# A change to a kernel

A Trainium2 kernel in raw Bass. Each change is traced through the code before it is run; then its result is given, and at the end why.

## The inputs

From the reference program:

~~~python
D_MODEL = 1024
BATCH = 1
SEQ = 512
DEPTH = 1
DEC_BATCH = 8
DEC_SEQ = 16
PAST_LEN = 512
CHUNK = 64
MIX_WIDTH = D_MODEL
HEAD_DIM = 64
ATT_WIDTH = D_MODEL // 2
ATT_HEADS = ATT_WIDTH // HEAD_DIM
CONV_CH = MIX_WIDTH - ATT_WIDTH
CONV_WIDTH = 31
IN_COLS = 3 * ATT_WIDTH + 2 * CONV_CH
Q_BLOCK = 128
PEER_HEADS = 8
PEER_KEY_DIM = 256
PEER_HALF = PEER_KEY_DIM // 2
N_KEYS = 128
N_EXPERTS = N_KEYS * N_KEYS
PEER_TOPK = 16
PEER_TOKEN_BLOCK = 256
EPS = 1e-6
kernel_name = "hybrid_stickbreak_conformer_peer_stream_step"
_drawn_inputs = setup_inputs
def setup_inputs(seed: int = 0) -> dict:
    key = jax.random.key(seed)
    ks = jax.random.split(key, 20)
    f32 = jnp.float32
    nrm = lambda k, shape, s: jax.random.normal(k, shape, f32) * s
    return {
        "x_prompt": nrm(ks[0], (BATCH, SEQ, D_MODEL), 1.0),
        "x_sample": nrm(ks[1], (DEC_BATCH, DEC_SEQ, D_MODEL), 1.0),
        "cache_k": nrm(ks[2], (DEPTH, DEC_BATCH, ATT_HEADS, PAST_LEN, HEAD_DIM), 1.0),
        "cache_v": nrm(ks[3], (DEPTH, DEC_BATCH, ATT_HEADS, PAST_LEN, HEAD_DIM), 1.0),
        "state_conv": nrm(ks[4], (DEPTH, DEC_BATCH, CONV_WIDTH - 1, CONV_CH), 0.5),
        "norm1_g": 1.0 + nrm(ks[5], (DEPTH, D_MODEL), 0.02),
        "w_in": nrm(ks[6], (DEPTH, D_MODEL, IN_COLS), D_MODEL ** -0.5),
        "q_norm_g": 1.0 + nrm(ks[7], (DEPTH, HEAD_DIM), 0.02),
        "k_norm_g": 1.0 + nrm(ks[8], (DEPTH, HEAD_DIM), 0.02),
        "conv_w": nrm(ks[9], (DEPTH, CONV_WIDTH, CONV_CH), CONV_WIDTH ** -0.5),
        "conv_b": nrm(ks[10], (DEPTH, CONV_CH), 0.01),
        "conv_ln_g": 1.0 + nrm(ks[11], (DEPTH, CONV_CH), 0.02),
        "conv_ln_b": nrm(ks[12], (DEPTH, CONV_CH), 0.01),
        "w_out": nrm(ks[13], (DEPTH, MIX_WIDTH, D_MODEL), MIX_WIDTH ** -0.5),
        "norm2_g": 1.0 + nrm(ks[14], (DEPTH, D_MODEL), 0.02),
        "peer_wq": nrm(ks[15], (DEPTH, D_MODEL, PEER_HEADS * PEER_KEY_DIM), D_MODEL ** -0.5),
        "peer_keys": nrm(ks[16], (DEPTH, 2, N_KEYS, PEER_HALF), PEER_HALF ** -0.5),
        "peer_u": nrm(ks[17], (DEPTH, N_EXPERTS, D_MODEL), D_MODEL ** -0.5),
        "peer_v": nrm(ks[18], (DEPTH, N_EXPERTS, D_MODEL), 0.5),
    }
def setup_inputs(seed=0):
    import zlib
    import numpy as np
    out = dict(_drawn_inputs(seed))
    spreads = {}
    factors = {'q_norm_g': 10.691,
     'k_norm_g': 8.655,
     'conv_b': 2.738,
     'conv_ln_b': 11.359,
     'conv_ln_g': 2.724,
     'norm2_g': 2.699}
    for name, (base, spread) in spreads.items():
        noise = np.random.default_rng([zlib.crc32(name.encode()), seed]).standard_normal(out[name].shape)
        drawn = base * np.exp(spread * noise) if base else spread * noise
        out[name] = __import__('jax').numpy.asarray(drawn.astype(out[name].dtype))
    for name, factor in factors.items():
        out[name] = (out[name] * factor).astype(out[name].dtype)
    return out
~~~

## The kernel

This version passes the check below. Parts that the changes do not touch are left out, as marked.

~~~python
from contextlib import ExitStack
import concourse.bass as bass
from concourse import mybir
F32 = mybir.dt.float32
BF16 = mybir.dt.bfloat16
U32 = mybir.dt.uint32
ALU = mybir.AluOpType
ACT = mybir.ActivationFunctionType
AX_X = mybir.AxisListType.X
P = 128
D = 1024
DC = D // P
SEQ = 512
DEC_B, DEC_T = 8, 16
PAST = 512
HEADS, HD = 8, 64
AW = HEADS * HD
CC = AW // P
# ... lines 19 to 21 left out
KR = PAST // P
# ... lines 23 to 30 left out
NT = 1 + SEQ // P
PASSES = [[0, 1], [2, 3, 4]]
TMAX = max(len(t) for t in PASSES) * P
GATE, CONVA, KEY, VAL, QRY = 4, 3, 1, 2, 0
BLOCKS = (GATE, CONVA, KEY, VAL, QRY)
TURNED = (CONVA, KEY, QRY)
# ... lines 37 to 42 stand in the diff
    for p, tiles in enumerate(PASSES):
        n0 = p * WPP
        if p == 0:
            items += [("wload", 0), ("wload", 1)]
        items += [("norm", p, u) for u in tiles] + [("fence", "norm", p)]
        body = []
        for j, blk in enumerate(BLOCKS):
            body += [("proj", p, blk, u) for u in tiles]
# ... lines 51 to 64 stand in the diff
        out, done = [], 0
        for i, it in enumerate(body):
            out.append(it)
# ... lines 68 to 91 left out
    for it, cost in zip(items[start:], costs):
# ... lines 93 to 120 left out
    for it in items:
        if it[0] not in ("dots", "add", "ycopy"):
# ... lines 123 to 129 left out
def trunk(nc, x_prompt, x_sample, cache_k, cache_v, state_conv, norm1_g, w_in, q_norm_g, k_norm_g,
# ... lines 131 to 135 left out
    for it in items:
# ... lines 137 to 144 left out
        return sum(1 for it in of[:upto] if it[2] in blocks)
    ctx = ExitStack()
    with ctx:
        def sb(name, shape, dt=F32):
            return ctx.enter_context(nc.sbuf_tensor(name, shape, dt))
        def sem(name):
            return ctx.enter_context(nc.semaphore(name))
# ... lines 152 to 154 left out
        kT = sb("kT", [P, CC, NT * P])
        v_sb = sb("v_sb", [P, NT, AW])
        q_or_top = sb("q_or_top", [P, CC * TMAX])
        hT = sb("hT", [P, DC, TMAX])
        mixT = sb("mixT", [P, DC, TMAX])
        wbuf = sb("wbuf", [P, 2, DC, 512])
        convP = sb("convP", [P, CC, HIST + SEQ])
        work = sb("work", [P, 4096])
        g2_bc = sb("g2_bc", [P, D])
        diag = sb("diag", [P, 2, GRP, P])
        ident = sb("ident", [P, P])
        neg_ident = sb("neg_ident", [P, P])
        neg_from = sb("neg_from", [P, P])
        neg_after = sb("neg_after", [P, P])
        neg_ones = sb("neg_ones", [P, P])
        mean_ones = sb("mean_ones", [P, P])
        ident_b = sb("ident_b", [P, P], BF16)
        masks = sb("masks", [P, 2 * P], BF16)
        keysT = sb("keysT", [P, 2, NKEY])
        NPR = DC + 3 * CC + 1
        par = sb("par", [P, NPR])
# ... lines 176 to 191 left out
        qT = q_or_top[:, :].rearrange("p (c t) -> p c t", c=CC)
# ... lines 193 to 195 left out
        uflat = u_rows[:, :, :, :].rearrange("p a g d -> p (a g d)")
        vflat = v_rows[:, :, :, :].rearrange("p a g d -> p (a g d)")
        vc = vflat.rearrange("p (s b h r d) -> p s b h r d", s=2, b=DEC_B, h=2, r=KR)
# ... lines 199 to 204 stand in the diff
        key_rows = uflat[:, o + 1664:o + 1920].rearrange("p (a d) -> p a d", a=2)
        kc = tok_rows[:, :, :].rearrange("p a d -> p (a d)").rearrange(
            "p (b r h d) -> p b r h d", b=DEC_B, h=2, r=KR)
        xs = work[:, 0:2 * D].rearrange("p (a d) -> p a d", a=2)
        h2s = work[:, 2 * D:4 * D].rearrange("p (a d) -> p a d", a=2)
        sig = work[:, 0:1536].rearrange("p (a d) -> p a d", a=3)
        raw = work[:, 1536:2560].rearrange("p (a d) -> p a d", a=2)
        sqr = work[:, 2560:3072]
        tsrc = work[:, 3072:4096].rearrange("p (a d) -> p a d", a=2)
# ... lines 214 to 219 stand in the diff
        rest = work[:, 2 * TMAX:2 * TMAX + 3 * P].rearrange("p (a t) -> p a t", a=3)
        cand = work[:, 0:2048].rearrange("p (h c) -> p h c", h=PH)
        eq = work[:, 2048:4096].rearrange("p (j a) -> p j a", a=PK)
# ... lines 223 to 233 left out
        ps = ctx.enter_context(nc.psum_tensor("ps", [P, 4096], F32))
        def bank(b, n=1):
            return ps[:, 512 * b:512 * (b + n)]
# ... lines 237 to 246 left out
        setup_tr = sem("setup_tr")
# ... lines 248 to 260 left out
        head_rstd = sem("head_rstd")
        turn_src = sem("turn_src")
        turn_mm = sem("turn_mm")
# ... lines 264 to 275 stand in the diff
        att_w = sem("att_w")
        att_o = sem("att_o")
        att_ev = sem("att_ev")
# ... lines 279 to 317 left out
        def last(kind, p, of=None):
# ... lines 319 to 321 left out
        for n, it in enumerate(turned):
# ... lines 323 to 329 left out
        def fence(eng, stage, p):
            if stage == "norm":
                eng.wait_ge(norm_ev, 2 * last("norm", p))
                eng.wait_ge(norm_rstd, 2 * last("norm", p))
            if stage == "proj":
                n = last("proj", p)
                nt = last(None, p, turned)
                eng.wait_ge(proj_read_act, count(projs, n, (GATE, KEY, VAL, QRY)))
# ... lines 338 to 345 left out
            if stage == "att":
                eng.wait_ge(att_ev, last("att", p))
# ... lines 348 to 361 left out
        def wait_stored(eng, sems, n):
            eng.wait_ge(sems[(n - 1) % 2], 16 * ((n + 1) // 2))
        def wslot(n):
# ... lines 365 to 370 stand in the diff
        @block.sync
        def _(sp):
            def load_params():
                r = 0
                for src, n in ((norm1_g, DC), (conv_b, CC), (conv_ln_g, CC), (conv_ln_b, CC)):
                    sp.dma_start(par_rows[r:r + n, :], src[0].rearrange("(c p) -> c p", p=P)).then_inc(params_in, 16)
                    r += n
                for i in range(2):
                    sp.dma_start(par_rows[r:r + 1, HD * i:HD * i + HD], q_norm_g).then_inc(params_in, 16)
                sp.dma_start(tap_rows[0:TAPS, :], conv_w[0]).then_inc(params_in, 16)
                sp.dma_start(key_rows, peer_keys[0].rearrange("a n d -> n a d")).then_inc(params_in, 16)
                sp.dma_start(kg_bc[:, :], k_norm_g.to_broadcast([P, HD])).then_inc(params_in, 16)
            def load_late_params():
# ... lines 384 to 386 left out
                sp.dma_start(g2_bc[:, :], norm2_g.to_broadcast([P, D])).then_inc(hist_in, 16)
                sp.dma_start(conv_sample[0, :, 0:HIST - DEC_T, :],
                             state_conv[0, :, DEC_T:HIST, :]).then_inc(hist_in, 16)
# ... lines 390 to 399 left out
            def load_w(n):
# ... lines 401 to 412 left out
                if j < 5:
                    b = BLOCKS[j]
                    src = w_in[0][:, 512 * b:512 * b + 512]
                elif j < 7:
                    src = w_out[0][:, 512 * (j - 5):512 * (j - 5) + 512]
                else:
                    src = peer_wq[0][:, 512 * (j - 7):512 * (j - 7) + 512]
                sp.dma_start(wslot(n), src.rearrange("(c p) n -> p c n", p=P)).then_inc(w_in_slot[n % 2], 16)
            def store_proj(it):
                _, p, blk, u = it
                if blk == VAL:
                    sp.wait_ge(proj_read_act, count(projs, nth(it), (GATE, KEY, VAL, QRY)))
                    if u == 0:
                        for b in range(DEC_B):
                            sp.dma_start(v_sample[0, b].rearrange("h t d -> t h d"),
                                         v_sb[DEC_T * b:DEC_T * b + DEC_T, 0, :].rearrange(
                                             "p (h d) -> p h d", h=HEADS)).then_inc(v_out, 16)
                    else:
                        sp.dma_start(v_prompt[0, 0, :, (u - 1) * P:u * P, :].rearrange("h t d -> t h d"),
                                     v_sb[:, u, :].rearrange("p (h d) -> p h d", h=HEADS)).then_inc(v_out, 16)
                if blk in TURNED:
# ... lines 434 to 437 left out
                    src = tsrc[:, n % 2, :]
                    if blk == KEY and u == 0:
                        for b in range(DEC_B):
                            sp.dma_start(k_sample[0, b].rearrange("h t d -> t h d"),
                                         src[DEC_T * b:DEC_T * b + DEC_T, :].rearrange(
                                             "p (h d) -> p h d", h=HEADS)).then_inc(turn_out[n % 2], 16)
                    elif blk == KEY:
                        sp.dma_start(k_prompt[0, 0, :, (u - 1) * P:u * P, :].rearrange("h t d -> t h d"),
                                     src.rearrange("p (h d) -> p h d", h=HEADS)).then_inc(turn_out[n % 2], 16)
                    elif u == 0:
                        for b in range(DEC_B):
                            sp.dma_start(conv_sample[0, b, HIST - DEC_T:HIST, :],
                                         src[DEC_T * b:DEC_T * b + DEC_T, :]).then_inc(turn_out[n % 2], 16)
                    else:
                        sp.dma_start(conv_prompt[0, 0], src[P - HIST:P, :]).then_inc(turn_out[n % 2], 16)
            def load_cache(c, what):
                for b in range(DEC_B):
                    if what == "k":
                        if c >= 1:
                            sp.wait_ge(kturn_mm, DEC_B * (c - 1) + b + 1)
                        for h in range(2):
                            sp.dma_start(kc[:, b, :, h, :],
                                         cache_k[0, b, 2 * c + h].rearrange("(p r) d -> p r d", r=KR)
# ... lines 461 to 467 stand in the diff
            def store_out(it):
                n, u = nth(it), it[2]
                sp.wait_ge(out_add, n)
# ... lines 471 to 473 left out
            def load_peer_rows(t):
# ... lines 475 to 477 left out
                else:
                    sp.wait_ge(kturn_mm, DEC_B * (HEADS // 2))
# ... lines 480 to 488 left out
            for i, it in enumerate(items):
# ... lines 490 to 503 left out
                elif kind == "projend" and it[1] == 0:
                    load_cache(0, "v")
                    load_cache(1, "v")
                elif kind == "kturn":
                    c, b = it[1:]
# ... lines 509 to 518 stand in the diff
                    if it[2] == PASSES[it[1]][0]:
                        load_x(it)
                        load_x(("out", it[1], PASSES[it[1]][1]))
                    elif it[2] != PASSES[it[1]][1]:
# ... lines 523 to 531 left out
            sp.wait_ge(v_out, 16 * (DEC_B + NT - 1))
# ... lines 533 to 535 left out
        def _(pool):
# ... lines 537 to 576 left out
            for t in range(NT):
                pool.wait_ge(pick_done, nth(("pick", slot_in_pass[t][0], t)))
                first = 1 if t == 0 else 0
# ... lines 580 to 586 left out
        def _(pe):
            def setup():
# ... lines 589 to 596 left out
                ins.then_inc(setup_tr, 1)
            def history():
                pe.wait_ge(hist_in, 16 * 3)
                for a in range(2):
# ... lines 601 to 605 left out
                    ins.then_inc(setup_tr, 1)
            def norm(it):
# ... lines 608 to 616 left out
            def proj(it):
                _, p, blk, u = it
                n = nth(it)
                ts = slot_in_pass[u][1]
                wn = p * WPP + BLOCKS.index(blk)
                wait_weights(pe, wn)
                if n >= 5:
# ... lines 624 to 626 left out
                    else:
                        pe.wait_ge(proj_read_act, count(projs, n - 4, (GATE, KEY, VAL, QRY)))
# ... lines 629 to 633 left out
            def turn(it):
# ... lines 635 to 638 left out
                for c in range(CC):
                    ins = pe.transpose(bank(4 + n % 2)[:, c * P:(c + 1) * P], tsrc[:, n % 2, c * P:(c + 1) * P],
                                       ident[:, :])
                ins.then_inc(turn_mm, 1)
            def kturn(it):
                _, c, b = it
                n = nth(it)
                pe.wait_ge(kc_in[b], 32 * (c + 1))
                if n >= 3:
                    pe.wait_ge(kturn_ev_act if (n - 3) % 2 == 0 else kturn_ev_dve, (n - 3) // 2 + 1)
# ... lines 649 to 680 stand in the diff
                        z = bank(zb + min(kb, 2))
                        o = 2 * P if kb == 3 else 0
                        if kb >= 1:
                            pe.matmul(z[:, o:o + P], ident_b[:, :], masks[:, P:2 * P], start=(kb < 3), stop=False,
                                      skip_group_check=True)
                        if kb in (1, 2):
                            pe.matmul(z[:, P:TMAX - q0], kT[rows, c, (kb + 1) * P:(kb + 2) * P],
                                      qT[rows, c, q0 + P:TMAX], start=False, stop=False, skip_group_check=True)
                            ins = pe.matmul(z[:, 0:P], kT[rows, c, (kb + 1) * P:(kb + 2) * P],
                                            qT[rows, c, q0:q0 + P], start=False, stop=False, skip_group_check=True)
                        else:
                            ins = pe.matmul(z[:, o:o + TMAX - q0], kT[rows, c, (kb + 1) * P:(kb + 2) * P],
                                            qT[rows, c, q0:TMAX], start=(kb == 0), stop=False,
# ... lines 694 to 714 stand in the diff
                        if kb <= 1:
                            return ls[:, kb, q0:TMAX]
                        if kb == 2:
                            return ls[:, 2, q0 - P:2 * P]
                        return ls[:, 2, 2 * P:3 * P]
                    for kb in range(4):
                        q0 = max(kb - 1, 0) * P
                        z = bank(zb + min(kb, 2))
                        base = (2 * P if kb == 3 else 0) - q0
                        for j in range(kb, 4):
                            qj = max(j - 1, 0) * P
                            ins = pe.matmul(z[:, base + qj:base + TMAX], (neg_from if j == kb else neg_ones)[:, :],
# ... lines 727 to 733 stand in the diff
                lo = HD * (h % 2)
# ... lines 735 to 750 stand in the diff
                        q0 = max(kb - 1, 0) * P
                        w = (ws[:, kb, :] if kb <= 1 else ws[:, 2, 0:2 * P] if kb == 2 else ws[:, 2, 2 * P:3 * P])
                        ins = pe.matmul(orow[:, q0:TMAX], v_sb[:, kb + 1, head], w, start=(kb == 0), stop=(kb == 3),
                                        skip_group_check=True)
                ins.then_inc(att_o, 1)
# ... lines 756 to 768 left out
            def out_mms(it, half):
                _, p, u = it
                ts = slot_in_pass[u][1]
                wn = p * WPP + 5 + half
                wait_weights(pe, wn)
# ... lines 774 to 784 left out
            def query(p, m):
                n = UNITS * p + m + 1
                t = len(PASSES[p]) * P
                wn = p * WPP + 7 + m // 4
                wait_weights(pe, wn)
# ... lines 790 to 815 left out
            def seed(t):
# ... lines 817 to 819 left out
                for j in range(2):
                    ins = pe.matmul(y_ps[:, 512 * j:512 * j + 512], ident[:, :],
                                    tok_rows[:, 2 + t % 2, 512 * j:512 * j + 512], start=True, stop=False,
                                    skip_group_check=True)
                ins.then_inc(seeded, 1)
            def add(t, g):
# ... lines 826 to 828 left out
            for i, it in enumerate(items):
# ... lines 830 to 845 left out
                elif kind == "kturn":
                    kturn(it)
                elif kind == "att":
                    scores(it[1], it[2])
# ... lines 850 to 856 stand in the diff
                    ln(it[1])
                elif kind == "outhalf":
                    out_mms(it, 0)
# ... lines 860 to 879 left out
        def _(act):
# ... lines 881 to 897 left out
            def norm(it):
# ... lines 899 to 908 left out
            def proj(it):
                _, p, blk, u = it
# ... lines 911 to 915 left out
                if blk == GATE:
                    act.wait_ge(norm_rstd, 2 * last("norm", p))
                    use("exp ln")
                    s = sig[:, ts, :]
                    nc.scalar.activation(s, b, ACT.Exp, scale=rstd[:, 1, u:u + 1]).then_inc(proj_read_act, 1)
                    act.wait_ge(proj_read_act, count(projs, n, (GATE, KEY, VAL, QRY)))
                    then(nc.scalar.activation(s, s, ACT.Ln, bias=1.0))
                    nc.scalar.activation(s, s, ACT.Exp, scale=-1.0).then_inc(gate_made, 1)
                elif blk == VAL:
                    nc.scalar.activation(v_sb[:, u, :], b, ACT.Copy, scale=rstd[:, 0, u:u + 1]).then_inc(proj_read_act, 1)
                else:
# ... lines 927 to 929 left out
                    nc.scalar.activation(raw[:, r % 2, :], b, ACT.Copy, scale=rstd[:, 0, u:u + 1]).then_inc(proj_read_act, 1)
                    act.wait_ge(head_ms, r)
                    rms(hs8[:, :], 1.0 / HD, hs8[:, :]).then_inc(head_rstd, 1)
            def turn_copy(it):
                _, p, blk, u = it
                n, ts = turned.index(it), slot_in_pass[u][1]
                act.wait_ge(turn_mm, n + 1)
# ... lines 937 to 942 stand in the diff
                    for c in range(CC):
                        ins = nc.scalar.copy(convS[:, c, :, HIST:HIST + DEC_T],
                                             src[:, c, :].rearrange("p (b t) -> p b t", b=DEC_B))
                else:
# ... lines 947 to 978 stand in the diff
                then(nc.scalar.activation(s, s, ACT.Exp, scale=-1.0))
                nc.scalar.activation(s, s, ACT.Ln, bias=1.0).then_inc(att_log, 1)
            def ln(p):
                t = len(PASSES[p]) * P
                act.wait_ge(ln_dve, 4 * p + 1)
                nc.scalar.activation(lnsq[:, :, 0:t], mixT[:, CC:2 * CC, 0:t], ACT.Square).then_inc(ln_act, 1)
# ... lines 985 to 987 left out
                nc.scalar.activation(lnr[:, 0:t], lnr[:, 0:t], ACT.Exp, scale=-0.5).then_inc(ln_act, 1)
                act.wait_ge(ln_dve, 4 * p + 2)
                for c in range(CC):
                    nc.scalar.activation(mixT[:, CC + c, 0:t], mixT[:, CC + c, 0:t], ACT.Identity,
                                         scale=par[:, DC + CC + c:DC + CC + c + 1],
                                         bias=par[:, DC + 2 * CC + c:DC + 2 * CC + c + 1]).then_inc(ln_act, 1)
# ... lines 994 to 997 left out
                nc.scalar.activation(e4, e4, ACT.Exp, scale=-1.0).then_inc(ln_act, 1)
            def out(it):
# ... lines 1000 to 1002 left out
                first = it[2] == PASSES[it[1]][0]
                if n >= 3:
                    act.wait_ge(out_tr, n - 2 if not first else n - 1)
                    wait_stored(act, h2_out, n - 2 if not first else n - 1)
# ... lines 1007 to 1016 left out
            def query_copy(p, m):
# ... lines 1018 to 1022 left out
                nc.scalar.copy(qh[:, m % 2, 0:t], bank(m % 2)[:, 0:t]).then_inc(query_ev, 1)
# ... lines 1024 to 1033 left out
            def diag_group(half, n):
# ... lines 1035 to 1037 left out
                for k in range(GRP):
                    ins = nc.scalar.activation(diag[:, half, k, :], ident[:, :], ACT.Copy,
                                               scale=coef[:, half, k:k + 1])
                ins.then_inc(diag_done, 1)
            def y_copy(t):
                act.wait_ge(v_used, NGRP * (t + 1))
                act.wait_ge(seeded, t + 1)
                nc.scalar.copy(tok_rows[:, 2 + t % 2, :], y_ps).then_inc(y_read, 1)
# ... lines 1046 to 1048 left out
            for it in vector_items:
# ... lines 1050 to 1054 left out
                elif kind == "fence":
                    fence(act, it[1], it[2])
                    if it[1] == "norm" and it[2] == 0:
                        act.wait_ge(setup_tr, 3)
# ... lines 1059 to 1070 left out
                    turn_copy(("proj", it[1], BLOCKS[-1], PASSES[it[1]][-1]))
                elif kind == "kturn":
                    c, b = it[1:]
# ... lines 1074 to 1088 stand in the diff
                    ln(it[1])
                elif kind == "out":
                    out(it)
# ... lines 1092 to 1113 left out
        def _(dve):
# ... lines 1115 to 1120 left out
            def setup():
# ... lines 1122 to 1125 left out
                dve.wait_ge(setup_tr, 1)
# ... lines 1127 to 1132 left out
            def norm(it):
# ... lines 1134 to 1136 left out
                for j in range(2):
                    src = bank(2 * (n % 2) + j).rearrange("p (c t) -> p c t", c=4)
# ... lines 1139 to 1146 left out
            def proj(it):
                _, p, blk, u = it
# ... lines 1149 to 1159 left out
                elif blk in (KEY, QRY):
                    t = turned.index(it)
                    r = count(projs, n, (KEY, QRY))
                    dve.wait_ge(proj_read_act, count(projs, n, (GATE, KEY, VAL, QRY)))
                    src = raw[:, r % 2, :]
                    then(v.tensor_tensor(sqr, src, src, ALU.mult))
                    v.tensor_reduce(hs8[:, :], sqr.rearrange("p (h d) -> p h d", h=HEADS), AX_X,
                                    ALU.add).then_inc(head_ms, 1)
# ... lines 1168 to 1180 left out
            def conv(p, w):
# ... lines 1182 to 1187 left out
                for c in range(CC):
# ... lines 1189 to 1192 left out
                    else:
                        parts.append((c, convP[:, c, P + w:P + w + TMAX], mixT[:, CC + c, 0:TMAX]))
                base = 0 if p == 0 else 2 * CC * TAPS
                for i, (c, src, acc) in enumerate(parts):
                    if w:
                        dve.wait_ge(conv_step, base + len(parts) * (w - 1) + i + 1)
                        v.scalar_tensor_tensor(out=acc, in0=src, scalar=tapw[:, c, w:w + 1], in1=acc,
                                               op0=ALU.mult, op1=ALU.add).then_inc(conv_step, 1)
                    else:
# ... lines 1202 to 1212 stand in the diff
                    l = lsum.rearrange("p (a t) -> p a t", a=3)
                dve.wait_ge(att_log, n)
                if h >= 1:
                    dve.wait_ge(att_c, n - 1)
                ins = v.scalar_tensor_tensor(out=l, in0=z, scalar=0.0, in1=s, op0=ALU.max, op1=ALU.add)
# ... lines 1218 to 1225 stand in the diff
            def ln(p):
                t = len(PASSES[p]) * P
                c4 = mixT[:, CC:2 * CC, 0:t]
                dve.wait_ge(ln_mm, 2 * p + 1)
                v.tensor_tensor(c4, c4, bank(1)[:, 0:t].unsqueeze(1).to_broadcast([P, CC, t]),
# ... lines 1231 to 1240 left out
            def out(it):
# ... lines 1242 to 1245 left out
                v.tensor_tensor(xs[:, m % 2, :], xs[:, m % 2, :], bank(2 * slot_in_pass[u][1], 2), ALU.add).then_inc(out_add, 1)
# ... lines 1247 to 1338 left out
            for it in vector_items:
                kind = it[0]
                if kind == "setup":
                    setup()
                elif kind == "norm":
# ... lines 1344 to 1349 stand in the diff
                    c, b = it[1:]
# ... lines 1351 to 1358 stand in the diff
                    att(it[1], it[2])
                elif kind == "ln":
                    ln(it[1])
# ... lines 1362 to 1388 left out
def kernel(**inputs):
# ... lines 1390 to 1394 left out
    for name in _INS:
        a = _np.ascontiguousarray(inputs[name])
        arrays[f"in_{name}_dram"] = a
        args.append(nc.dram_tensor(f"in_{name}_dram", a.shape, F32, kind="ExternalInput").ap())
    for i, shape in enumerate(_OUTS):
        args.append(nc.dram_tensor(f"out_{i}_dram", shape, F32, kind="ExternalOutput").ap())
# ... lines 1401 to 1403 left out
~~~

## The check

Each version is built for the chip and then run in the instruction-level simulator with its race detector on. The run must end, and the outputs must be finite and agree with the reference within bounds. A version can fail by a data race, a semaphore race, a deadlock, NaN or inf, wrong values, a read of memory that it has not written, or a refusal by the build. The simulator fills memory that was never written with NaN and refuses most reads of bytes that still belong to an earlier tile. The race detector takes semaphore waits and drains, with what follows from them, as order. Queue order serves between TensorE's matmuls and transposes, except in the row-tile case below; on another engine it does not order a compute instruction's write after an earlier compute instruction's read, whatever the distance. It also counts as data races, when nothing orders them, two engines on one PSUM bank and 32-partition quadrant, reads included; two matmuls from different row tiles of one tiling mode into one bank and quadrant; and two Pool instructions in which different Q7 cores both read or both write the same 16 partitions, the cores being counted from each operand's start partition. A wait on an engine's compute instruction covers its earlier compute instructions. Most reads of SBUF or PSUM bytes last written under another tensor's name are refused, padding included.

## Change 1, to the kernel above

~~~diff
--- before.py
+++ after.py
@@ -37,6 +37,8 @@
 WPP = len(BLOCKS) + 2 + 4
 PICK_STEPS = 4
 COST = {"norm": 4, "proj": 7, "att": 4, "attsum": 4, "ln": 9, "outhalf": 8, "out": 9, "query": 6.5, "pickstep": 7, "pick": 7}
+def att_units(p):
+    return HEADS // 2 if p == 0 else HEADS
 def plan():
     items = [("setup",)]
     peers = [(t, g) for t in (0, 1) for g in range(NGRP)]
@@ -51,14 +53,14 @@
             body.append(("wload", n0 + j + 2))
         body.append(("projend", p))
         body.append(("fence", "proj", p))
-        for h in range(HEADS):
-            if p == 0 and h % 2 == 0:
-                body += [("kturn", h // 2, b) for b in range(DEC_B)]
+        for h in range(att_units(p)):
+            if p == 0:
+                body += [("kturn", h, b) for b in range(DEC_B)]
             body.append(("att", p, h))
             if h >= 1:
                 body.append(("attsum", p, h - 1))
         body.append(("attend", p))
-        body.append(("attsum", p, HEADS - 1))
+        body.append(("attsum", p, att_units(p) - 1))
         first = 2 * len(tiles) + 2 + 1
         taps = [("conv", p, w) for w in range(TAPS)]
         slots = [i for i in range(first, len(body)) if body[i][0] in ("proj", "att", "attsum")]
@@ -199,6 +201,7 @@
         kTc = uflat[:, 0:4096].rearrange("p (b r k) -> p b r k", b=DEC_B, r=KR)
         convS = uflat[:, 4096:4096 + CC * DEC_B * 46].rearrange("p (c b w) -> p c b w", c=CC, b=DEC_B)
         o = 4096 + CC * DEC_B * 46
+        q_pairs = uflat[:, o:o + 1024].rearrange("p (c b h t) -> p c b h t", c=CC, b=DEC_B, h=2)
         hist_rows = uflat[:, o:o + 1024].rearrange("p (a c) -> p a c", a=2)
         tap_rows = uflat[:, o + 1024:o + 1536]
         par_rows = uflat[:, o + 1536:o + 1664]
@@ -214,6 +217,8 @@
         soft = work[:, 0:1152]
         lsum = work[:, 1152:2304]
         wts = work[:, 2304:3456]
+        lsum2 = work[:, 0:1536]
+        wts2 = work[:, 2304:3840]
         lnsq = work[:, 0:CC * TMAX].rearrange("p (c t) -> p c t", c=CC)
         lnr = work[:, CC * TMAX:CC * TMAX + TMAX]
         qh = work[:, 0:2 * TMAX].rearrange("p (a t) -> p a t", a=2)
@@ -264,12 +269,14 @@
         turn_ev = sem("turn_ev")
         turn_out = [sem("turn_out0"), sem("turn_out1")]
         v_out = sem("v_out")
+        q_pairs_clear = sem("q_pairs_clear")
         kc_in = [sem(f"kc_in{b}") for b in range(DEC_B)]
         vc_in = [sem("vc_in0"), sem("vc_in1")]
         kturn_mm = sem("kturn_mm")
         kturn_ev_act = sem("kturn_ev_act")
         kturn_ev_dve = sem("kturn_ev_dve")
         att_z = sem("att_z")
+        first_scored = sem("first_scored")
         att_log = sem("att_log")
         att_l = sem("att_l")
         att_c = sem("att_c")
@@ -365,6 +372,8 @@
             return wbuf[:, n % 2, :, :]
         def wait_weights(eng, n):
             eng.wait_ge(w_in_slot[n % 2], 16 * (n // 2 + 1))
+        def unit(p, h):
+            return h + 1 + sum(att_units(i) for i in range(p))
         def z_banks(p, h):
             return 3 * (h % 2)
         block = ctx.enter_context(nc.Block())
@@ -461,7 +470,7 @@
                                          ).then_inc(kc_in[b], 16)
                     else:
                         if c >= 2 and b == 0:
-                            sp.wait_ge(att_o, 2 * (c - 1))
+                            sp.wait_ge(att_o, c - 1)
                         sp.dma_start(vc[:, c % 2, b, :, :, :].rearrange("p h r d -> p h (r d)"),
                                      cache_v[0, b, 2 * c:2 * c + 2].rearrange("h (p r) d -> p h (r d)", r=KR)
                                      ).then_inc(vc_in[c % 2], 16)
@@ -509,10 +518,8 @@
                     if b == DEC_B - 1:
                         if c + 1 < HEADS // 2:
                             load_cache(c + 1, "k")
-                elif kind == "att" and it[1] == 0 and it[2] % 2 == 0 and it[2] >= 2:
-                    c = it[2] // 2 + 1
-                    if 2 <= c < HEADS // 2:
-                        load_cache(c, "v")
+                elif kind == "attsum" and it[1] == 0 and it[2] + 2 < att_units(0):
+                    load_cache(it[2] + 2, "v")
                 elif kind == "fence":
                     fence(sp, it[1], it[2])
                 elif kind == "out":
@@ -649,32 +656,43 @@
                 if n <= 2:
                     pe.wait_ge(turn_ev, last(None, 0, turned))
                 for r in range(KR):
-                    ins = pe.transpose(bank(2 + 3 * (b % 2))[:, r * P:(r + 1) * P], kc[:, b, r, :, :].rearrange("p h d -> p (h d)"), ident[:, :])
+                    ins = pe.transpose(bank(6 + b % 2)[:, r * P:(r + 1) * P],
+                                       kc[:, b, r, :, :].rearrange("p h d -> p (h d)"), ident[:, :])
                 ins.then_inc(kturn_mm, 1)
             def scores(p, h):
-                n = HEADS * p + h + 1
+                n = unit(p, h)
                 zb = z_banks(p, h)
                 if h >= 2:
                     pe.wait_ge(att_ev, n - 2)
                 c, lo = h // 2, HD * (h % 2)
                 rows = slice(lo, lo + HD)
                 if p == 0:
+                    c = h
                     pe.wait_ge(kturn_ev_act, (DEC_B // 2) * (c + 1))
                     pe.wait_ge(kturn_ev_dve, (DEC_B // 2) * (c + 1))
-                    first = True
+                    q2 = q_pairs[:, c, :, :, :].rearrange("p b h t -> p (b h t)")
                     for r in range(KR):
                         for b in range(DEC_B):
-                            o = r * P + b * DEC_T
-                            pe.matmul(bank(zb)[:, o:o + DEC_T], kTc[rows, b, r, :],
-                                      qT[rows, c, b * DEC_T:(b + 1) * DEC_T],
-                                      start=first, stop=False, skip_group_check=True)
-                            first = False
-                    pe.matmul(bank(zb + 1)[:, 0:2 * P], ident_b[:, :], masks[:, :], start=True, stop=False,
-                              skip_group_check=True)
+                            o = (r % 2) * 2 * P + b * 2 * DEC_T
+                            pe.matmul(bank(zb + r // 2)[:, o:o + 2 * DEC_T], kTc[:, b, r, :],
+                                      q2[:, b * 2 * DEC_T:(b + 1) * 2 * DEC_T],
+                                      start=(r % 2 == 0 and b == 0), stop=False, skip_group_check=True)
+                    zn = bank(zb + 2)
+                    pe.matmul(zn[:, 0:2 * P].rearrange("p (b h t) -> p b h t", b=DEC_B, h=2), ident_b[:, :],
+                              masks[:, 0:P].rearrange("p (b t) -> p b t", b=DEC_B).unsqueeze(2)
+                              .to_broadcast([P, DEC_B, 2, DEC_T]), start=True, stop=False, skip_group_check=True)
+                    pe.matmul(zn[:, 0:2 * P], kT[:, c, 0:P], q2, start=False, stop=False, skip_group_check=True)
                     for i in range(2):
-                        ins = pe.matmul(bank(zb + 1)[:, i * P:(i + 1) * P], kT[rows, c, i * P:(i + 1) * P],
-                                        qT[rows, c, i * P:(i + 1) * P], start=False, stop=False,
+                        zp = zn[:, (2 + i) * P:(3 + i) * P]
+                        rows = slice(HD * i, HD * i + HD)
+                        pe.matmul(zp, ident_b[:, :], masks[:, P:2 * P], start=False, stop=False,
+                                  skip_group_check=True)
+                        if i == 1:
+                            pe.wait_ge(first_scored, c + 1)
+                        ins = pe.matmul(zp, kT[rows, c, P:2 * P], qT[rows, c, P:2 * P], start=False, stop=False,
                                         skip_group_check=True)
+                        if i == 0:
+                            ins.then_inc(first_scored, 1)
                 else:
                     for kb in range(4):
                         q0 = max(kb - 1, 0) * P
@@ -694,21 +712,22 @@
                                             skip_group_check=True)
                 ins.then_inc(att_z, 1)
             def weigh(p, h):
-                n = HEADS * p + h + 1
+                n = unit(p, h)
                 zb = z_banks(p, h)
                 c = h // 2
                 pe.wait_ge(att_l, n)
                 if p == 0:
-                    za, zn = bank(zb), bank(zb + 1)
-                    pe.matmul(za, neg_ident[:, :], lsum[:, 0:KR * P], start=False, stop=False, skip_group_check=True)
-                    pe.matmul(za.rearrange("p (r t) -> p r t", r=KR), neg_after[:, :],
-                              lsum[:, 0:P].unsqueeze(1).to_broadcast([P, KR, P]),
-                              start=False, stop=False, skip_group_check=True)
-                    pe.matmul(za.rearrange("p (r t) -> p r t", r=KR), neg_ones[:, :],
-                              lsum[:, KR * P:(KR + 1) * P].unsqueeze(1).to_broadcast([P, KR, P]),
-                              start=False, stop=True, skip_group_check=True)
-                    ins = pe.matmul(zn[:, 0:2 * P], neg_from[:, :], lsum[:, KR * P:(KR + 2) * P],
-                                    start=False, stop=True, skip_group_check=True)
+                    for j in range(2):
+                        z2 = bank(zb + j).rearrange("p (r t) -> p r t", r=2)
+                        pe.matmul(bank(zb + j), neg_ident[:, :], lsum2[:, 512 * j:512 * j + 512], start=False,
+                                  stop=False, skip_group_check=True)
+                        pe.matmul(z2, neg_after[:, :], lsum2[:, 0:2 * P].unsqueeze(1).to_broadcast([P, 2, 2 * P]),
+                                  start=False, stop=False, skip_group_check=True)
+                        pe.matmul(z2, neg_ones[:, :],
+                                  lsum2[:, 8 * P:10 * P].unsqueeze(1).to_broadcast([P, 2, 2 * P]),
+                                  start=False, stop=True, skip_group_check=True)
+                    ins = pe.matmul(bank(zb + 2), neg_from[:, :], lsum2[:, 8 * P:12 * P], start=False, stop=True,
+                                    skip_group_check=True)
                 else:
                     ls = lsum.rearrange("p (a t) -> p a t", a=3)
                     def part(kb, q0):
@@ -727,7 +746,7 @@
                                             part(j, qj), start=False, stop=(j == 3), skip_group_check=True)
                 ins.then_inc(att_c, 1)
             def sum_values(p, h):
-                n = HEADS * p + h + 1
+                n = unit(p, h)
                 zb = z_banks(p, h)
                 c = h // 2
                 pe.wait_ge(att_w, n)
@@ -735,16 +754,22 @@
                 head = slice(h * HD, (h + 1) * HD)
                 orow = bank(zb)[lo:lo + HD, :]
                 if p == 0:
+                    c = h
                     pe.wait_ge(vc_in[c % 2], 16 * DEC_B * (c // 2 + 1))
-                    pe.matmul(orow[:, 0:P], v_sb[:, 0, head], wts[:, KR * P:(KR + 1) * P], start=True, stop=False,
-                              skip_group_check=True)
-                    for b in range(DEC_B):
-                        for r in range(KR):
-                            o = r * P + b * DEC_T
-                            pe.matmul(orow[:, b * DEC_T:(b + 1) * DEC_T], vc[:, c % 2, b, h % 2, r, :],
-                                      wts[:, o:o + DEC_T], start=False, stop=(r == KR - 1), skip_group_check=True)
-                    ins = pe.matmul(orow[:, P:2 * P], v_sb[:, 1, head], wts[:, (KR + 1) * P:(KR + 2) * P],
-                                    start=False, stop=True, skip_group_check=True)
+                    wn = wts2[:, 8 * P:10 * P].rearrange("p (b h t) -> p b h t", b=DEC_B, h=2)
+                    for i in range(2):
+                        orow = bank(zb)[HD * i:HD * i + HD, :]
+                        head = slice((2 * c + i) * HD, (2 * c + i + 1) * HD)
+                        pe.matmul(orow[:, 0:P].rearrange("p (b t) -> p b t", b=DEC_B), v_sb[:, 0, head],
+                                  wn[:, :, i, :], start=True, stop=False, skip_group_check=True)
+                        for b in range(DEC_B):
+                            for r in range(KR):
+                                o = r * 2 * P + b * 2 * DEC_T + i * DEC_T
+                                pe.matmul(orow[:, b * DEC_T:(b + 1) * DEC_T], vc[:, c % 2, b, i, r, :],
+                                          wts2[:, o:o + DEC_T], start=False, stop=(r == KR - 1),
+                                          skip_group_check=True)
+                        ins = pe.matmul(orow[:, P:2 * P], v_sb[:, 1, head], wts2[:, (10 + i) * P:(11 + i) * P],
+                                        start=False, stop=True, skip_group_check=True)
                 else:
                     ws = wts.rearrange("p (a t) -> p a t", a=3)
                     for kb in range(4):
@@ -850,7 +875,7 @@
                     if it[2] >= 1:
                         weigh(it[1], it[2] - 1)
                 elif kind == "attend":
-                    weigh(it[1], HEADS - 1)
+                    weigh(it[1], att_units(it[1]) - 1)
                 elif kind == "attsum":
                     sum_values(it[1], it[2])
                 elif kind == "ln":
@@ -937,6 +962,14 @@
                 src = bank(4 + n % 2).rearrange("p (c t) -> p c t", c=CC)
                 if blk == KEY:
                     ins = nc.scalar.copy(kT[:, :, u * P:(u + 1) * P], src)
+                elif blk == QRY and u == 0:
+                    act.wait_ge(q_pairs_clear, 1)
+                    for h in range(2):
+                        rows = slice(HD * h, HD * h + HD)
+                        for c in range(CC):
+                            ins = nc.scalar.activation(q_pairs[rows, c, :, h, :],
+                                                       src[rows, c, :].rearrange("p (b t) -> p b t", b=DEC_B),
+                                                       ACT.Copy, scale=par[rows, NPR - 1:NPR])
                 elif blk == QRY:
                     ins = nc.scalar.activation(qT[:, :, ts * P:(ts + 1) * P], src, ACT.Copy, scale=par[:, NPR - 1:NPR])
                 elif u == 0:
@@ -947,32 +980,37 @@
                     ins = nc.scalar.copy(convP[:, :, HIST + (u - 1) * P:HIST + u * P], src)
                 ins.then_inc(turn_ev, 1)
             def weights(p, h):
-                n = HEADS * p + h + 1
+                n = unit(p, h)
                 act.wait_ge(att_c, n)
                 if n >= 2:
                     act.wait_ge(att_o, n - 1)
                 use("exp ln")
                 if p == 0:
-                    z, w = bank(z_banks(p, h), 2)[:, 0:(KR + 2) * P], wts[:, 0:(KR + 2) * P]
+                    z, w = bank(z_banks(p, h), 3), wts2
                 else:
                     z = bank(z_banks(p, h), 3).rearrange("p (a t) -> p a t", a=3)[:, :, 0:TMAX]
                     w = wts.rearrange("p (a t) -> p a t", a=3)
                 nc.scalar.activation(w, z, ACT.Exp).then_inc(att_w, 1)
             def head_copy(p, h):
-                n = HEADS * p + h + 1
+                n = unit(p, h)
                 t = len(PASSES[p]) * P
                 lo = HD * (h % 2)
                 act.wait_ge(att_o, n)
+                if p == 0:
+                    nc.scalar.copy(mixT[:, h, 0:t], bank(z_banks(p, h))[:, 0:t]).then_inc(att_ev, 1)
+                    return
                 nc.scalar.copy(mixT[lo:lo + HD, h // 2, 0:t], bank(z_banks(p, h))[lo:lo + HD, 0:t]).then_inc(att_ev, 1)
             def softplus_tail(p, h):
-                n = HEADS * p + h + 1
+                n = unit(p, h)
                 if p == 0:
-                    z, s = bank(z_banks(p, h), 2)[:, 0:(KR + 2) * P], soft[:, 0:(KR + 2) * P]
+                    z, s = bank(z_banks(p, h), 3), lsum2
                 else:
                     z = bank(z_banks(p, h), 3).rearrange("p (a t) -> p a t", a=3)[:, :, 0:TMAX]
                     s = soft.rearrange("p (a t) -> p a t", a=3)
                 act.wait_ge(att_z, n)
-                if n >= 2:
+                if p == 0 and h >= 1:
+                    act.wait_ge(att_c, n - 1)
+                elif n >= 2:
                     act.wait_ge(att_l, n - 1)
                 use("exp ln")
                 then(nc.scalar.activation(s, z, ACT.Abs))
@@ -1074,15 +1112,15 @@
                     if b % 2 == 0:
                         act.wait_ge(kturn_mm, nth(it))
                         if c >= 1 and b == 0:
-                            act.wait_ge(att_z, 2 * c)
+                            act.wait_ge(att_z, c)
                         nc.scalar.copy(kTc[:, b, :, :].rearrange("p r k -> p (r k)"),
-                                       bank(2)).then_inc(kturn_ev_act, 1)
+                                       bank(6)).then_inc(kturn_ev_act, 1)
                 elif kind == "att":
                     softplus_tail(it[1], it[2])
                     if it[2] >= 1:
                         weights(it[1], it[2] - 1)
                 elif kind == "attend":
-                    weights(it[1], HEADS - 1)
+                    weights(it[1], att_units(it[1]) - 1)
                 elif kind == "attsum":
                     head_copy(it[1], it[2])
                 elif kind == "ln":
@@ -1202,11 +1240,10 @@
                         v.tensor_scalar(acc, src, tapw[:, c, 0:1], par[:, DC + c:DC + c + 1], ALU.mult,
                                         ALU.add).then_inc(conv_step, 1)
             def att(p, h):
-                n = HEADS * p + h + 1
+                n = unit(p, h)
                 dve.wait_ge(att_z, n)
                 if p == 0:
-                    w = (KR + 2) * P
-                    z, s, l = bank(z_banks(p, h), 2)[:, 0:w], soft[:, 0:w], lsum[:, 0:w]
+                    z, s, l = bank(z_banks(p, h), 3), lsum2, lsum2
                 else:
                     z = bank(z_banks(p, h), 3).rearrange("p (a t) -> p a t", a=3)[:, :, 0:TMAX]
                     s = soft.rearrange("p (a t) -> p a t", a=3)
@@ -1218,8 +1255,8 @@
                 if p == 0:
                     then(ins)
                     for r in range(KR - 2, -1, -1):
-                        ins = v.tensor_tensor(lsum[:, r * P:(r + 1) * P], lsum[:, r * P:(r + 1) * P],
-                                              lsum[:, (r + 1) * P:(r + 2) * P], ALU.add)
+                        ins = v.tensor_tensor(lsum2[:, 2 * r * P:2 * (r + 1) * P], lsum2[:, 2 * r * P:2 * (r + 1) * P],
+                                              lsum2[:, 2 * (r + 1) * P:2 * (r + 2) * P], ALU.add)
                         if r:
                             then(ins)
                 ins.then_inc(att_l, 1)
@@ -1344,6 +1381,10 @@
                     norm(it)
                 elif kind == "fence":
                     fence(dve, it[1], it[2])
+                    if it[1] == "norm" and it[2] == 0:
+                        dve.wait_ge(setup_tr, 3)
+                        v.memset(q_pairs[:, :, :, :, :].rearrange("p c b h t -> p (c b h t)"),
+                                 0.0).then_inc(q_pairs_clear, 1)
                 elif kind == "proj":
                     proj(it)
                 elif kind == "kturn":
@@ -1351,8 +1392,8 @@
                     if b % 2 == 1:
                         dve.wait_ge(kturn_mm, nth(it))
                         if c >= 1 and b == 1:
-                            dve.wait_ge(att_z, 2 * c)
-                        v.tensor_copy(kTc[:, b, :, :].rearrange("p r k -> p (r k)"), bank(5)).then_inc(kturn_ev_dve, 1)
+                            dve.wait_ge(att_z, c)
+                        v.tensor_copy(kTc[:, b, :, :].rearrange("p r k -> p (r k)"), bank(7)).then_inc(kturn_ev_dve, 1)
                 elif kind == "conv":
                     conv(it[1], it[2])
                 elif kind == "att":
~~~

### Trace

1. Hunks in order.
- `att_units`: 4 units in pass 0, 8 in pass 1; `plan` emits eight `kturn` items before every pass-0 unit.
- New views: `q_pairs` over the bytes of `hist_rows`; `lsum2 = work[:, 0:1536]`; `wts2 = work[:, 2304:3840]`.
- New semaphores `q_pairs_clear`, `first_scored`; `unit(p, h)` numbers units 1..4, then 5..12.
- SP: V-cache wait `att_o >= c - 1`; V loads move to `attsum` items.
- PE: `kturn` to banks 6/7; pass-0 `scores`, `weigh`, `sum_values` handle a head pair in banks `zb..zb+2`.
- ACT: `q_pairs` written in `turn_copy`; `weights`, `head_copy`, `softplus_tail` widened; `att_z >= c`; bank 6.
- DVE: `att` in place on `lsum2`; memset of `q_pairs`; `att_z >= c`; bank 7.

2. `q_pairs`. Is it cleared while `hist_rows` is live? `history()` reads it and increments `setup_tr` twice after the one increment in `setup()`, total 3; `dve.wait_ge(setup_tr, 3)` precedes the memset. ACT writes after `act.wait_ge(q_pairs_clear, 1)`. PE reads after `pe.wait_ge(turn_ev, last(None, 0, turned))` in `kturn` n<=2. Both views belong to one tensor, so no foreign-name read. The off-head halves stay zero, so the 128-row contraction against `kTc[:, b, r, :]` picks one head per column.

3. Banks 6/7 in `kturn`. Transpose n into bank `6 + b % 2` waits for the evacuation of n-2: n=3 waits `kturn_ev_act >= 1`, n=4 `kturn_ev_dve >= 1`, n=32 `kturn_ev_dve >= 15`. Which banks `proj` and `history` use is left out. The move takes the transposes off banks 2 and 5, which the scores now fill. `kTc` is overwritten for c>=1 after `att_z >= c`, and unit c-1 is n=c: closed on both engines.

4. `scores`, accumulation. c=0, zb=0: r=0,b=0 writes bank 0 columns 0:32 with start; r=1,b=7 writes 480:512; r=2,b=0 starts bank 1. Bank 2 starts with the sample mask on 0:256; the prompt masks on 256:384 and 384:512 carry `start=False`. The Trainium skill, "PSUM — Partial Sum Buffer", states that a starting matmul clears the written bits of the whole bank on the quadrants it writes, and that a later non-starting one overwrites where the bit is clear. The columns are disjoint and all 128 partitions are written, so they overwrite. All 1536 columns are written before ACT reads them.

5. Row tiles in `zn`. `kT[rows, c, P:2 * P]` with rows 0:64 (i=0) and 64:128 (i=1) are two row tiles of one mode into bank `zb + 2`, all quadrants. Is there order? i=0 does `then_inc(first_scored, 1)`; i=1 waits `first_scored >= c + 1`: values 1, 2, 3, 4, one increment per unit. Within a unit this closes it. Unit c+2 reuses the bank after `att_ev >= n - 2`, which follows `att_o` and so covers unit c's matmuls. `att_z` hangs on the i=1 matmul, a different instruction. Pass 1 alternates heads between banks 0..2 and 3..5 as before.

6. `lsum2` chain. ACT unit n writes it after `att_c >= n - 1`, the end of the previous `weigh`, which itself waited `att_l >= n - 1`, covering DVE. DVE reads after `att_log >= n`; PE after `att_l >= n`. Is there a cycle? PE order: scores 0, kturns 1, scores 1, weigh 0, kturns 2, scores 2. ACT order: tail 0, evacuations 1, tail 1, weights 0. Tail 1 waits `att_c >= 1`; weigh 0 needs only `att_l >= 1`, from DVE att 0, which precedes DVE's evacuations. No cycle.

7. Order around `attsum`. The body is att 1, attsum 0, kturns 2, att 2. PE: weigh 0, sum 0 (waits `att_w >= 1`, given by ACT after tail 1), kturns 2, scores 2 (waits `att_ev >= 1`, from `head_copy` 0). `weights` n waits `att_o >= n - 1` before rewriting `wts2`. Bank zb is overwritten by `sum_values` after `att_w >= n`. DVE's read of those banks ends before `att_l`. Closed.

8. `wts2` extent. It now reaches 3840, inside `tsrc` slot 1 (3584:4096). The old `wts` at 2304:3072 (pass 0) did not touch `tsrc`, though pass 1's 2304:3456 overlapped slot 0. SP stores read `tsrc` for KEY and CONVA items. In pass 0 the turned order is CONVA u0, u1, KEY u0, u1, QRY u0, u1, slots 0,1,0,1,0,1; each stored slot is later rewritten by a QRY item, whose waits on `turn_out` are left out, as is most of the `proj` fence. PE's reads of `tsrc` end before `turn_ev`, which `kturn` waits for. The printed lines show no unordered pair.

9. V cache. At `attsum` 0 SP loads c=2 after `att_o >= 1`, slot 0 free; at `attsum` 1, c=3 after `att_o >= 2`. `sum_values` waits `vc_in[c % 2] >= 128 * (c // 2 + 1)`: 128, 128, 256, 256. Can later increments meet the first wait? The second batch issues only after `att_o`, which follows that wait. SP order: k(1) at kturn(0,7), k(2) at kturn(1,7), v(2), k(3) at kturn(2,7), v(3). PE's kturns 2 need k(2), issued earlier; kturns 3 need k(3), behind `att_o >= 1`, which sum 0 gives before kturns 2. No cycle.

10. Values. Column layout is r*256 + b*32 + h*16 + t in scores, `lsum2` and `wts2`. DVE suffix sums run r=2,1,0 over 256-wide blocks, with `then` between. `weigh` subtracts own suffix, `neg_after` on block 0, and `neg_ones` on 1024:1280; `neg_from` covers 1024:1536, 512 columns. `sum_values` i=1 starts on partitions 64:128 of bank zb. Does it clear i=0's bits? Only quadrants 2 and 3 are cleared, and i=0's group is finished. `orow[:, P:2 * P]` overwrites on clear bits. Both use 128 contraction rows, so these are column tiles. `head_copy` writes `mixT[:, h, 0:256]`, head 2c above 2c+1, as before.

11. Pass boundary. Unit 5 on ACT waits `att_z >= 5` and `att_l >= 4`, not `att_c`, and writes `soft`, which overlaps `lsum2` read by weigh 3. ACT earlier ran `weights(0, 3)`, waiting `att_c >= 4`, so the read is covered. `fence` uses `last("att", p)`, giving 4 and 12, matching `unit`.

12. Legality. The DVE op has one PSUM tensor input and an in-place SBUF operand. ACT already read across three banks. Every matmul output stays within one bank; the new mask operand is bf16 with three free dims, one a broadcast, and a contiguous output. `par[rows, ...]` starts at the same partition as `src[rows]`. No SBUF is added.

13. Forecast. No fault follows from the printed lines. The riskiest new access is the pair of row-tile matmuls into bank `zb + 2`, closed by `pe.wait_ge(first_scored, c + 1)`. Remaining exposure lies in `wts2` over `tsrc` slot 1 and the first use of banks 6/7, whose deciding lines are left out. The version is expected to pass.

Verdict before the run: it passes the check (chance of passing: 72 in 100).

### Result

The version passed the check.

## Why change 1 passed

A near version failed with a data race:

~~~text
PsumBankConflict: PSUM bank conflict (core 0): PE WRITE(ps) and the earlier PE WRITE(ps) both use PSUM bank 2, partitions 0-31, and nothing orders them: the earlier instruction is PE instruction #203 and engine PE is only synchronized with PE instructions through #167. PSUM collision: two Tensor Engine matmuls from different row tiles (stationary operands at SBUF partitions 0 and 64, tiling mode 64x128) write the same PSUM bank quadrant (partitions 0-127 and 0-127) without ordering. The PE array runs different row tiles of one tiling mode concurrently; on trn2 this is NRT error 1004 (PSUM_COLLISION) at 4 or more fp32 columns per matmul and silently wrong sums at 1-2 columns.
[cut]
~~~

From that version to this one:

~~~diff
--- before.py
+++ after.py
@@ -277,4 +277,5 @@
         kturn_ev_dve = sem("kturn_ev_dve")
         att_z = sem("att_z")
+        first_scored = sem("first_scored")
         att_log = sem("att_log")
         att_l = sem("att_l")
@@ -687,6 +688,10 @@
                         pe.matmul(zp, ident_b[:, :], masks[:, P:2 * P], start=False, stop=False,
                                   skip_group_check=True)
+                        if i == 1:
+                            pe.wait_ge(first_scored, c + 1)
                         ins = pe.matmul(zp, kT[rows, c, P:2 * P], qT[rows, c, P:2 * P], start=False, stop=False,
                                         skip_group_check=True)
+                        if i == 0:
+                            ins.then_inc(first_scored, 1)
                 else:
                     for kb in range(4):
~~~

The weakest place is the prompt part of pass-0 `scores`. The loop `for i in range(2)` multiplies `kT[rows, c, P:2 * P]` with rows 0:64 and then 64:128, and both results go to `zn = bank(zb + 2)`, columns 256:384 and 384:512, on all 128 partitions. These are two row tiles writing one bank and its quadrants. The Trainium skill, "PSUM — Partial Sum Buffer", states that different row tiles must not access one bank at once, that software has to synchronise them, and that different columns of a bank still collide.

The kernel orders them: the i=0 matmul does `ins.then_inc(first_scored, 1)`, and `pe.wait_ge(first_scored, c + 1)` stands before the i=1 matmul, with counts 1 to 4 for c = 0 to 3.

The near version lacks these lines. Its message names PSUM bank 2 (`zb + 2` with `zb` = 0), stationary operands at partitions 0 and 64, and tiling mode 64x128, which fits this pair, likely at c = 0. The full-row mask matmul issued between the two stands in that version too and did not count as order. Before the change a pass-0 unit held one head, and `z_banks` sent even and odd heads to different banks. Message and skill page agree; a chip run is not run.

The trace in hindsight. The forecast was right. Step 5 decided it: it found the two row tiles in bank `zb + 2` and closed them with `first_scored >= c + 1`, the lines the near version lacks. 

Three places rested on left-out lines. Step 2's count of `setup_tr` to 3 assumed the placement of the increments in `history()`, whose loop body is partly omitted. Step 3 could not see which banks `proj` and `history` use. Step 8 could not see the waits that free `tsrc` before `wts2` covers 3072:3840, all of slot 0 and part of slot 1. The pass settles these doubts for the simulator's check: no race on `q_pairs`, banks 6 and 7, or either slot of `tsrc`.

To carry over. When a change puts two heads into one PSUM bank, check the start partition of each matmul's stationary operand: if 64-row slices at partitions 0 and 64, in one tiling mode, write the same bank and quadrant, a wait that covers the first (here on a semaphore increment on it) or an explicit drain is needed before the second, even with disjoint columns and one queue.
